# A change to a kernel

A Trainium2 kernel in Tile for eight cores. Each change is traced through the code before it is run; then its result is given, and at the end why.

## The inputs

From the reference program:

~~~python
D_MODEL = 2048
BATCH = 1
SEQ = 256
DEPTH = 1
GRID_W = 64
CTX_LEN = 256
HEAD_DIM = 128
N_Q_HEADS = 16
N_KV_HEADS = 4
Q_PER_KV = N_Q_HEADS // N_KV_HEADS
ATTN_WIDTH = N_Q_HEADS * HEAD_DIM
KV_WIDTH = N_KV_HEADS * HEAD_DIM
N_FOURIER_GROUPS = 4
FOURIER_GROUP_DIM = 256
FOURIER_WIDTH = N_FOURIER_GROUPS * FOURIER_GROUP_DIM
N_BRANCHES = 2
Q_END = ATTN_WIDTH
K_END = Q_END + KV_WIDTH
V_END = K_END + KV_WIDTH
F_END = V_END + FOURIER_WIDTH
IN_WIDTH = F_END + N_BRANCHES * D_MODEL
D_FF = 4 * D_MODEL
N_MOD = 6
Q_BLOCK = 128
ROPE_THETA = 10000.0
ROPE_AXIS_PAIRS = HEAD_DIM // 4
EPS = 1e-6
kernel_name = 'hybrid_gqa_fnet_adaln_prefix_block'
_drawn_inputs = setup_float32
def setup_float32(seed: int = 0) -> dict:
    key = jax.random.key(0)
    ks = jax.random.split(key, 17)
    def nrm(k, shape, scale):
        return jax.random.normal(k, shape, dtype=jnp.float32) * scale
    return {
        'x': nrm(ks[0], (BATCH, SEQ, D_MODEL), 1.0),
        'c': nrm(ks[1], (BATCH, D_MODEL), 1.0),
        'ctx': nrm(ks[2], (BATCH, CTX_LEN, D_MODEL), 1.0),
        'c_ctx': nrm(ks[3], (D_MODEL,), 1.0),
        'w_ada': nrm(ks[4], (DEPTH, D_MODEL, N_MOD * D_MODEL), 0.5 * D_MODEL ** -0.5),
        'b_ada': nrm(ks[5], (DEPTH, N_MOD * D_MODEL), 0.02),
        'norm1_g': 1.0 + nrm(ks[6], (DEPTH, D_MODEL), 0.02),
        'w_in': nrm(ks[7], (DEPTH, D_MODEL, IN_WIDTH), D_MODEL ** -0.5),
        'q_norm_g': 1.0 + nrm(ks[8], (DEPTH, HEAD_DIM), 0.02),
        'k_norm_g': 1.0 + nrm(ks[9], (DEPTH, HEAD_DIM), 0.02),
        'w_attn_o': nrm(ks[10], (DEPTH, ATTN_WIDTH, D_MODEL), ATTN_WIDTH ** -0.5),
        'w_fourier': nrm(ks[11], (DEPTH, FOURIER_WIDTH, D_MODEL), FOURIER_WIDTH ** -0.5),
        'w_out': nrm(ks[12], (DEPTH, D_MODEL, D_MODEL), D_MODEL ** -0.5),
        'norm2_g': 1.0 + nrm(ks[13], (DEPTH, D_MODEL), 0.02),
        'w1': nrm(ks[14], (DEPTH, D_MODEL, D_FF), D_MODEL ** -0.5),
        'w2': nrm(ks[15], (DEPTH, D_FF, D_MODEL), D_FF ** -0.5),
        'final_norm_g': 1.0 + nrm(ks[16], (D_MODEL,), 0.02),
    }
def setup_float32(seed=0):
    import zlib
    import numpy as np
    out = dict(_drawn_inputs(seed))
    spreads = {}
    factors = {'ctx': 6.324,
     'norm1_g': 8.0,
     'q_norm_g': 8.0,
     'k_norm_g': 8.0,
     'norm2_g': 5.904,
     'final_norm_g': 2.914}
    for name, (base, spread) in spreads.items():
        noise = np.random.default_rng([zlib.crc32(name.encode()), seed]).standard_normal(out[name].shape)
        drawn = base * np.exp(spread * noise) if base else spread * noise
        out[name] = jnp.asarray(drawn.astype(out[name].dtype))
    for name, factor in factors.items():
        out[name] = (out[name] * factor).astype(out[name].dtype)
    return out
def setup_inputs():
    return {k: jnp.asarray(v).astype(jnp.bfloat16) for k, v in setup_float32(0).items()}
~~~

## The kernel

This version passes the check below.

~~~python
import numpy as np
import concourse.bass as bass
from concourse import mybir
from concourse.libnrt import PhysicalAddress, get_dma_mask_from_physical, logical_to_physical_core_id
AX = ("core_a", "core_b", "hbm")
BF = mybir.dt.bfloat16
F16 = mybir.dt.float16
F32 = mybir.dt.float32
ACTF = mybir.ActivationFunctionType
OP = mybir.AluOpType
EPS = 1e-6
def input_shard_spec():
    return {
        "x": (None, None, AX),
        "ctx": (None, None, AX),
        "norm1_g": (None, AX),
        "norm2_g": (None, AX),
        "final_norm_g": (AX,),
        "w_attn_o": (None, None, AX),
        "w_fourier": (None, None, AX),
        "w_out": (None, None, AX),
        "w1": (None, None, AX),
        "w2": (None, AX, None),
    }
def _tables():
    p = np.arange(128)
    ident = np.eye(128)
    perm = np.zeros((128, 128))
    for i in range(64):
        perm[2 * i + 1, 2 * i] = -1.0
        perm[2 * i, 2 * i + 1] = 1.0
    inv = 1.0 / (10000.0 ** (np.arange(32) / 32.0))
    t = np.arange(256)
    ang = np.concatenate([(t // 64)[:, None] * inv, (t % 64)[:, None] * inv], axis=1)
    cos = np.repeat(np.cos(ang), 2, axis=1).T
    sin = np.repeat(np.sin(ang), 2, axis=1).T
    th = 2.0 * np.pi * ((t[:, None] * t[None, :]) % 256) / 256.0
    C, S = np.cos(th) / 16.0, np.sin(th) / 16.0
    seq = np.concatenate([C, S], axis=1)[0:128]
    a = np.concatenate([ident, perm], axis=1).astype(np.float16)
    ex = np.zeros((128, 2, 4))
    ex[:, 0] = [-0.5, 1.0, 0.0, 1.0]
    ex[:, 1] = [0.0, 0.0, 1.0, -1.0]
    b = np.concatenate([cos, sin], axis=1).astype(np.float16)
    return a, ex.reshape(128, 8).astype(np.float32), b, seq.astype(np.float16)
def _target(arm, r):
    ph = logical_to_physical_core_id(arm.logical - arm.logical % 8 + r, arm.node_id_4)
    pa = PhysicalAddress.from_phys(ph, node_id=arm.node_id_4)
    return dict(pid=pa.pnc, routing_id=pa.rid, dma_engine_mask=get_dma_mask_from_physical(int(arm) % 128, ph))
def kernel(tc, ins, outs):
    nc = tc.nc
    G = [list(range(8))]
    ET = mybir.EngineType
    SYNC = mybir.DependencyInfo(mybir.DependencyClass.Sync, mybir.DependencyReason.DATA)
    pid = nc.sync.partition_id()
    out = outs[0]
    ta, tex, tb, tseq = [nc.inline_tensor(t, name=f"tab{i}") for i, t in enumerate(_tables())]
    def kt(ap):
        return ap.rearrange("(t p) c -> p t c", p=128)
    def after(inst, *others):
        for o in others:
            tc.add_manual_dep(inst.ins, o.ins.name, SYNC, reason="pace")
        return inst
    with (
        tc.sbuf_pool(name="sb", bufs=1) as sb,
        tc.sbuf_pool(name="wk", bufs=2) as wk,
        tc.psum_pool(name="ps", bufs=8) as psp,
        tc.manual_schedule(engines={ET.PE, ET.SP, ET.Pool, ET.DVE, ET.Activation}),
    ):
        eps_t = sb.tile([128, 1], F32, name="eps_t")
        nc.vector.memset(eps_t[:], EPS)
        eps2k = sb.tile([128, 1], F32, name="eps2k")
        nc.vector.memset(eps2k[:], 2048 * EPS)
        one_t = sb.tile([128, 1], F32, name="one_t")
        nc.vector.memset(one_t[:], 1.0)
        ones = sb.tile([128, 128], BF, name="ones")
        nc.vector.memset(ones[:], 1.0 / 128)
        one8 = sb.tile([8, 128], BF, name="one8")
        nc.vector.memset(one8[:], 1.0)
        def power(dst, src, scale, ex, tmp, n=128):
            nc.scalar.activation(out=tmp, in_=src, func=ACTF.Ln, scale=scale, bias=eps_t[0:n])
            nc.scalar.activation(out=dst, in_=tmp, func=ACTF.Exp, scale=ex)
        def ps():
            return psp.tile([128, 512], F32, name="ps")
        mm = nc.tensor.matmul
        buf = lambda shape, dt, name, tag=None: sb.tile(shape, dt, name=name, **({"tag": tag} if tag else {}))
        xs = buf([128, 4, 256], BF, "xs")
        cst = buf([128, 256], F16, "cst")
        ident, perm = cst[:, 0:128], cst[:, 128:256]
        rows = buf([32, 128], BF, "rows")
        rowsn = buf([8, 128], BF, "rowsn")
        rows6 = buf([6, 256], BF, "rows6")
        r128 = lambda ap: ap.rearrange("(t p) -> t p", p=128)
        nc.scalar.dma_start(out=xs[:, 0:2, :], in_=kt(ins["x"][0]))
        nc.scalar.dma_start(out=xs[:, 2:4, :], in_=kt(ins["ctx"][0]))
        nc.scalar.dma_start(out=cst[:], in_=ta[:, :])
        nc.gpsimd.dma_start(out=rows[0:16], in_=r128(ins["c"][0]))
        nc.gpsimd.dma_start(out=rows[16:32], in_=r128(ins["c_ctx"]))
        nc.scalar.add_instruction(mybir.InstLoadActFuncSet(name=nc.get_next_instruction_name(), act_func_set_id=6, engine=ET.Activation))
        wada1 = buf([128, 16, 512], BF, "wada1", "tA")
        bada = ins["b_ada"][0].rearrange("(s d) -> s d", s=6)
        wada = ins["w_ada"][0].rearrange("k (s d) -> k s d", s=6)
        col = pid * 256
        def load_ada1(s, h, *dep):
            after(nc.sync.dma_start(
                out=wada1[:, 8 * h:8 * h + 8, 256 * s:256 * s + 256],
                in_=kt(wada[1024 * h:1024 * h + 1024, s, bass.ds(col, 256)]),
            ), *dep)
        parpe = nc.tensor.partition_id() % 2
        load_ada1(0, 0)
        nc.sync.dma_start(out=rows6[:], in_=bada[:, bass.ds(col, 256)])
        nc.sync.dma_start(out=rowsn[0:2], in_=r128(ins["norm1_g"][0]))
        load_ada1(0, 1)
        win = ins["w_in"][0]
        kv = pid // 2
        par = pid % 2
        ssq_o, ssq_a = buf([128, 4], F32, "ssq_o"), buf([128, 8, 4], F32, "ssq_a")
        hx_o, hx_a = buf([128, 2, 256], F16, "hx_o"), buf([128, 4096], F16, "hx_a")
        hc_o, hc_a = buf([128, 2, 256], F16, "hc_o"), buf([128, 4128], F16, "hc_a")
        hx_v, hc_v = (b[:, 0:4096].rearrange("p (r j f) -> p r j f", r=8, j=2) for b in (hx_a, hc_a))
        kv_o, kv_a = buf([128, 2, 256], F16, "kv_o"), buf([128, 2, 2, 256], F16, "kv_a")
        fp_o, fp_a = buf([128, 2, 256], F16, "fp_o"), buf([128, 2, 256], F16, "fp_a")
        f_o, f_a = buf([128, 256], F16, "f_o"), buf([128, 8, 256], F16, "f_a")
        o_o = [buf([128, 256], F16, f"o_o{j}") for j in range(2)]
        o_b = buf([128, 4096], F16, "o_b")
        o_a = [o_b[:, 2048 * j:2048 * j + 2048].rearrange("p (r f) -> p r f", r=8) for j in range(2)]
        m_o = [buf([128, 256], F16, f"m_o{j}") for j in range(2)]
        m_a = [buf([128, 8, 256], F16, f"m_a{j}") for j in range(2)]
        h2_o = [buf([128, 256], BF, f"h2_o{j}") for j in range(2)]
        h2_a = [o_b[:, 2048 * j:2048 * j + 2048].bitcast(BF).rearrange("p (r f) -> p r f", r=8) for j in range(2)]
        sq2_o, sq2_a = buf([1, 256], BF, "sq2_o"), buf([8, 256], BF, "sq2_a")
        pt_v = [hx_a[:, 2048 * t:2048 * t + 2048].bitcast(BF).rearrange("p (r f) -> p r f", r=8) for t in range(2)]
        fin_o = buf([128, 2, 258], BF, "fin_o")
        nc.vector.memset(fin_o[:], 0.0)
        nc.vector.memset(hc_a[:, 4096:4128], 0.0)
        fin_v = hc_a[:].bitcast(BF).rearrange("p (t r f) -> p t r f", r=8, t=2)
        shared = [ssq_a, hx_a, hc_a, kv_a, fp_a, f_a, o_b, *m_a, sq2_a]
        with tc.collective(replica_groups=G, shared_outs=[t[:] for t in shared], sems=22) as cc:
            sems = list(cc.sems)
            ap = lambda t: t if isinstance(t, bass.AP) else t[:]
            def gather(dst, src, pat, how="repeat"):
                sem = sems.pop(0)
                dst, src = ap(dst), ap(src)
                inc = cc.remote_dma_broadcast_einops(dst, src, remote_sem=sem, **{how: pat})
                cc.wait_inc(sem, inc, acquire=[dst])
            def pair(moves):
                sem = sems.pop(0)
                n = 0
                for arm in tc.SwitchCoreId([ET.Pool]):
                    r = arm.logical % 8
                    xfers = []
                    for dst, own, mate in moves(r % 2):
                        for src, to, half in ((mate, r ^ 1, 0x00FF), (own, r, 0xFF00)):
                            t = _target(arm, to)
                            xfers.append(bass.RemoteDMATransfer(
                                src=src, dsts=[bass.Dst(dst, rid=t["routing_id"], pnc=t["pid"], write_sem=sem.sem)],
                                dma_engine_mask=t["dma_engine_mask"] & half))
                    n = 8 * len(xfers)
                    cc.remote_dma_fused(xfers)
                cc.wait_inc(sem, n, acquire=[m[0] for c in range(2) for m in moves(c)])
            sq4 = []
            for t in range(4):
                junk = wk.tile([128, 256], BF, name="junk", tag="h256")
                if t < 2:
                    sq4.append(nc.scalar.activation(out=junk[:], in_=xs[:, t, :], func=ACTF.Square, accum_out=ssq_o[:, t:t + 1]))
                else:
                    sq4.append(nc.vector.tensor_tensor_reduce(out=junk[:], in0=xs[:, t, :], in1=xs[:, t, :], op0=OP.mult, op1=OP.add,
                                                              scale=1.0, scalar=0.0, accum_out=ssq_o[:, t:t + 1]))
            load_ada1(1, 0, *sq4)
            load_ada1(1, 1)
            wq = buf([128, 16, 256], BF, "wq", "tB")
            nc.sync.dma_start(out=rowsn[2:4], in_=r128(ins["norm2_g"][0]))
            nc.sync.dma_start(out=rowsn[4:6], in_=r128(ins["final_norm_g"]))
            nc.sync.dma_start(out=rowsn[6:7], in_=r128(ins["q_norm_g"][0]))
            nc.sync.dma_start(out=rowsn[7:8], in_=r128(ins["k_norm_g"][0]))
            wqs = win.rearrange("(r j p) c -> p r j c", j=2, p=128)
            wq4 = wq[:].rearrange("p (r j) c -> p r j c", j=2)
            nc.sync.dma_start(out=wq4[:, :, 0, :], in_=wqs[:, :, 0, bass.ds(col, 256)])
            nc.sync.dma_start(out=wq4[:, 0:4, 1, :], in_=wqs[:, 0:4, 1, bass.ds(col, 256)])
            rope = buf([128, 512], F16, "rope")
            nc.sync.dma_start(out=rope[:], in_=tb[:, :])
            kvx = buf([128, 4], F32, "kvx")
            nc.sync.dma_start(out=kvx[:], in_=tex[:, bass.ds(par * 4, 4)])
            gather(ssq_a, ssq_o, "R p f -> S p R f")
            rp = ps()
            mm(rp[:, 0:32], lhsT=rows[:], rhs=ident[0:32, 0:32], start=True, stop=True)
            vec = buf([128, 52], F32, "vec")
            nc.vector.tensor_copy(vec[:, 0:32], rp[:, 0:32])
            th = buf([128, 32], F32, "th")
            nc.scalar.activation(out=th[:], in_=vec[:, 0:32], func=ACTF.Exp, scale=-1.0)
            nc.vector.tensor_scalar(out=th[:], in0=th[:], scalar1=1.0, scalar2=None, op0=OP.add)
            nc.vector.reciprocal(out=th[:], in_=th[:])
            sil = buf([128, 16, 2], F16, "sil")
            for i in range(2):
                nc.vector.tensor_tensor(out=sil[:, :, i], in0=th[:, 16 * i:16 * i + 16], in1=vec[:, 16 * i:16 * i + 16], op=OP.mult)
            xT = buf([128, 2, 256], F32, "xT")
            xtp = ps()
            for j in range(2):
                for t in range(2):
                    mm(xtp[:, 256 * j + 128 * t:256 * j + 128 * t + 128], lhsT=xs[:, t, 128 * j:128 * j + 128], rhs=ident,
                       start=True, stop=True)
            mp = ps()
            def mod1_part(s, h):
                for i in (2 * s, 2 * s + 1):
                    for k in range(8 * h, 8 * h + 8):
                        mm(mp[:, 2 * i:2 * i + 2], lhsT=wada1[:, k, 128 * i:128 * i + 128], rhs=sil[:, k, :],
                           start=(i == 0 and k == 0), stop=(k == 15), skip_group_check=True)
            mod1_part(0, 0)
            rst = buf([128, 4], F32, "rst")
            nc.vector.tensor_reduce(out=rst[:], in_=ssq_a[:].rearrange("p r f -> p f r"), axis=mybir.AxisListType.X, op=OP.add)
            power(rst[:], rst[:], 1.0 / 2048, -0.5, rst[:])
            dg = buf([128, 4, 128], F16, "dg")
            for t in range(4):
                nc.vector.tensor_scalar(out=dg[:, t, :], in0=ident, scalar1=rst[:, t:t + 1], scalar2=None, op0=OP.mult)
            xh = [[ps() for _ in range(2)] for _ in range(2)]
            for s in range(2):
                for j in range(2):
                    for t in range(2):
                        mm(xh[s][j][:, 128 * t:128 * t + 128],
                           lhsT=xs[:, 2 * s + t, 128 * j:128 * j + 128], rhs=dg[:, 2 * s + t, :], start=True, stop=True)
            mod1_part(0, 1)
            rp2 = ps()
            mm(rp2[:, 0:2], lhsT=rowsn[0:2], rhs=ident[0:2, 0:2], start=True, stop=True)
            for j in range(2):
                mm(rp2[:, 16 + 6 * j:22 + 6 * j], lhsT=rows6[:, 128 * j:128 * j + 128], rhs=ident[0:6, 0:6], start=True, stop=True)
            nc.vector.tensor_copy(vec[:, 32:34], rp2[:, 0:2])
            nc.vector.tensor_copy(vec[:, 40:52], rp2[:, 16:28])
            n1g, n2g, fg = vec[:, 32:34], vec[:, 34:36], vec[:, 36:38]
            qg, kg = vec[:, 38:39], vec[:, 39:40]
            b_v = vec[:, 40:52].rearrange("p (j s) -> p s j", j=2)
            mod1_part(1, 0)
            mod1_part(1, 1)
            mod1 = buf([128, 4, 2], F32, "mod1")
            for i in range(2):
                nc.vector.tensor_tensor(out=mod1[:, :, i].rearrange("p (s j) -> p s j", s=2),
                                        in0=mp[:, 0:8].rearrange("p (s j b) -> p s j b", b=2, j=2)[:, :, :, i],
                                        in1=b_v[:, 0:2, :], op=OP.add)
            g1s = buf([128, 2, 2], F32, "g1s")
            for i in range(2):
                nc.vector.scalar_tensor_tensor(out=g1s[:, i, :], in0=mod1[:, 2:4, i], scalar=1.0, in1=n1g, op0=OP.add, op1=OP.mult)
            def modulated(s, ho, *dep):
                a = nc.vector.tensor_scalar(out=ho[:, 0, :], in0=xh[s][0][:, 0:256], scalar1=g1s[:, s, 0:1], scalar2=mod1[:, 0, s:s + 1],
                                            op0=OP.mult, op1=OP.add)
                b = nc.scalar.activation(out=ho[:, 1, :], in_=xh[s][1][:, 0:256], func=ACTF.Identity,
                                         scale=g1s[:, s, 1:2], bias=mod1[:, 1, s:s + 1])
                return [after(a, *dep), after(b, *dep)]
            hxdone = modulated(0, hx_o)
            for j in range(2):
                gather(hx_v[:, :, j, :], hx_o[:, j, :], "R p f -> S p R f")
            hx = lambda k: hx_v[:, k // 2, k % 2, :]
            hc = lambda k: hc_v[:, k // 2, k % 2, :]
            after(nc.sync.dma_start(out=wq4[:, 4:8, 1, :], in_=wqs[:, 4:8, 1, bass.ds(col, 256)]), *hxdone)
            wkvu = buf([128, 4096], BF, "wkvu", "tC")
            wkv = wkvu[:, 0:2048].rearrange("p (k c) -> p k c", k=16)
            wu = wkvu[:, 2048:4096].rearrange("p (k c) -> p k c", k=8)
            nc.sync.dma_start(out=wkv, in_=kt(win[:, bass.ds(par * 512 + kv * 128 + 2048, 128)]))
            nc.vector.tensor_copy(xT[:].rearrange("p a b -> p (a b)"), xtp[:])
            warm = ps()
            for _ in range(7):
                mm(warm[:], lhsT=ident, rhs=wq[:, 0:2, :].rearrange("p a b -> p (a b)"), start=True, stop=True)
            def norm_sq(p, n):
                sq = wk.tile([128, 512], BF, name="sq", tag="h512", bufs=6)
                nc.scalar.activation(out=sq[:, 0:n], in_=p, func=ACTF.Square)
                return sq
            def norm_rs(sq, n, ex=-0.5):
                sp = ps()
                mm(sp[:, 0:n], lhsT=ones[:], rhs=sq[:, 0:n], start=True, stop=True)
                rs = wk.tile([128, 512], F32, name="rs", tag="f512")
                power(rs[:, 0:n], sp[:, 0:n], 1.0, ex, rs[:, 0:n])
                return rs
            def norm_qn(p, rs, n):
                qn = wk.tile([128, 512], F16, name="qn", tag="h512", bufs=6)
                nc.vector.tensor_tensor(out=qn[:, 0:n], in0=p, in1=rs[:, 0:n], op=OP.mult)
                return qn
            def rope_mm(qn, n, gi):
                rp_ = ps()
                mm(rp_[:, 0:n], lhsT=pmg[:, gi, :], rhs=qn[:, 0:n], start=True, stop=True)
                return rp_
            def rope_vec(qn, rp_, a, gi, dst):
                t1 = wk.tile([128, 256], F16, name="t1", tag="t1", bufs=4)
                t2 = wk.tile([128, 256], F16, name="t2", tag="t1", bufs=4)
                nc.vector.tensor_tensor(out=t1[:], in0=qn[:, a:a + 256], in1=cosg[:, gi, :], op=OP.mult)
                nc.vector.tensor_tensor(out=t2[:], in0=rp_[:, a:a + 256], in1=tabs[gi][1][:, 256:512], op=OP.mult)
                nc.vector.tensor_tensor(out=dst, in0=t1[:], in1=t2[:], op=OP.add)
            qT = buf([128, 2, 256], F16, "qT")
            qp = ps()
            qmm = []
            for h in range(2):
                for j in range(2):
                    for k in range(h, 16, 2):
                        qmm.append(mm(qp[:, 256 * j:256 * j + 256], lhsT=wq[:, k, 128 * j:128 * j + 128], rhs=hx(k),
                                   start=(k == 0 and j == 0), stop=(k == 15), skip_group_check=True))
            hcdone = modulated(1, hc_o, qmm[0])
            for j in range(2):
                gather(hc_v[:, :, j, :], hc_o[:, j, :], "R p f -> S p R f")
            after(nc.sync.dma_start(out=wu, in_=wqs[:, :, par, bass.ds(kv * 256 + 3072, 256)]), *hcdone)
            dseq = buf([128, 2, 512], F16, "dseq")
            nc.sync.dma_start(out=dseq[:, 0, :], in_=tseq[:, :])
            q_sq = norm_sq(qp[:], 512)
            rp3 = ps()
            mm(rp3[:, 0:8], lhsT=rowsn[:], rhs=ident[0:8, 0:8], start=True, stop=True)
            nc.vector.tensor_copy(vec[:, 34:40], rp3[:, 2:8])
            cosg = buf([128, 2, 256], F16, "cosg")
            pmg = buf([128, 2, 128], F16, "pmg")
            kvg = buf([128, 1], F32, "kvg")
            nc.vector.scalar_tensor_tensor(out=kvg[:], in0=kg, scalar=kvx[:, 1:2], in1=kvx[:, 2:3], op0=OP.mult, op1=OP.add)
            ropekv = buf([128, 512], F16, "ropekv")
            nc.vector.tensor_scalar(out=ropekv[:, 0:256], in0=rope[:, 0:256], scalar1=kvx[:, 1:2], scalar2=kvx[:, 2:3], op0=OP.mult, op1=OP.add)
            nc.vector.tensor_scalar(out=ropekv[:, 256:512], in0=rope[:, 256:512], scalar1=kvx[:, 1:2], scalar2=None, op0=OP.mult)
            tabs = ((qg, rope), (kvg[:], ropekv))
            for i, (g, tab) in enumerate(tabs):
                sc = 1.0 if i else 128.0 ** -0.5
                nc.vector.tensor_scalar(out=cosg[:, i, :], in0=tab[:, 0:256], scalar1=g, scalar2=sc, op0=OP.mult, op1=OP.mult)
                nc.vector.tensor_scalar(out=pmg[:, i, :], in0=perm, scalar1=g, scalar2=sc, op0=OP.mult, op1=OP.mult)
            def kv_proj(src):
                p = ps()
                for k in (*range(0, 16, 2), *range(1, 16, 2)):
                    mm(p[:, 0:256], lhsT=wkv[:, k, :], rhs=src(k), start=(k == 0), stop=(k == 15))
                return p
            kp = kv_proj(hx)
            k_sq = norm_sq(kp[:, 0:256], 256)
            q_rs = norm_rs(q_sq, 512)
            q_qn = norm_qn(qp[:], q_rs, 512)
            kcp = kv_proj(hc)
            k_rs = norm_rs(k_sq, 256, kvx[:, 0:1])
            kc_sq = norm_sq(kcp[:, 0:256], 256)
            q_rp = rope_mm(q_qn, 512, 0)
            U = buf([128, 2, 256], F16, "U")
            up = ps()
            def u_part(t):
                for R in range(8):
                    mm(up[:, 256 * t:256 * t + 256], lhsT=hx_v[:, R, parpe, 128 * t:128 * t + 128], rhs=wu[:, R, :],
                       start=(R == 0), stop=(R == 7))
            u_part(0)
            rope_vec(q_qn, q_rp, 0, 0, qT[:, 0, :])
            k_qn = norm_qn(kp[:, 0:256], k_rs, 256)
            kc_rs = norm_rs(kc_sq, 256, kvx[:, 0:1])
            k_rp = rope_mm(k_qn, 256, 1)
            rope_vec(k_qn, k_rp, 0, 1, kv_o[:, 0, :])
            nc.vector.tensor_copy(dseq[:, 1, 0:512:2], dseq[:, 0, 0:512:2])
            u_part(1)
            kvdone = nc.vector.scalar_tensor_tensor(out=kv_o[:, 1, :], in0=kcp[:, 0:256], scalar=kvg[:], in1=kc_rs[:, 0:256],
                                                    op0=OP.mult, op1=OP.mult)
            pair(lambda c: [(kv_a[:, c, :, :], kv_o[:], kv_o[:])])
            kT = kv_a[:, 0, :, :].rearrange("p a b -> p (a b)")
            wg = buf([128, 16, 512], BF, "wg", "tD")
            def load_wg(i, h, *dep):
                after(nc.sync.dma_start(out=wg[:, 8 * h:8 * h + 8, 256 * i:256 * i + 256],
                                        in_=kt(win[1024 * h:1024 * h + 1024, bass.ds(col + 4096 + 2048 * i, 256)])), *dep)
            load_wg(0, 0)
            load_wg(0, 1)
            wf = buf([128, 8, 256], BF, "wf")
            nc.sync.dma_start(out=wf[:, 0:4, :], in_=kt(ins["w_fourier"][0, 0:512]))
            load_wg(1, 0, kvdone)
            load_wg(1, 1)
            nc.sync.dma_start(out=wf[:, 4:8, :], in_=kt(ins["w_fourier"][0, 512:1024]))
            wao = buf([128, 16, 256], BF, "wao", "tE")
            def load_wao(h, *dep):
                after(nc.sync.dma_start(out=wao[:, 8 * h:8 * h + 8, :], in_=kt(ins["w_attn_o"][0, 1024 * h:1024 * h + 1024])), *dep)
            load_wao(0)
            gt = buf([128, 2, 512], F32, "gt")
            gps = [None, None]
            def gate_part(i, h, js=(0, 1)):
                if gps[i] is None:
                    gps[i] = ps()
                for j in js:
                    for k in range(8 * h, 8 * h + 8):
                        mm(gps[i][:, 256 * j:256 * j + 256], lhsT=wg[:, k, 256 * i + 128 * j:256 * i + 128 * j + 128], rhs=hx(k),
                           start=(h == 0 and j == 0 and k == 0), stop=(k == 15), skip_group_check=True)
            def sigmoid(i):
                ge = gt[:, i, :]
                nc.vector.tensor_scalar(out=ge, in0=gps[i][:], scalar1=-80.0, scalar2=None, op0=OP.max)
                nc.scalar.activation(out=ge, in_=ge, func=ACTF.Exp, scale=-1.0)
                nc.scalar.activation(out=ge, in_=ge, func=ACTF.Ln, bias=one_t[:])
                nc.scalar.activation(out=ge, in_=ge, func=ACTF.Exp, scale=-1.0)
            nc.vector.tensor_scalar(out=dseq[:, 1, 1:512:2], in0=dseq[:, 0, 1:512:2], scalar1=-1.0, scalar2=None, op0=OP.mult)
            rope_vec(q_qn, q_rp, 256, 0, qT[:, 1, :])
            dneg = buf([128, 2, 256], F16, "dneg")
            nc.vector.tensor_scalar(out=dneg[:], in0=dseq[:, :, 256:512], scalar1=-1.0, scalar2=None, op0=OP.mult)
            nc.scalar.copy(out=U[:].rearrange("p a b -> p (a b)"), in_=up[:])
            gate_part(0, 0, (0,))
            ab = buf([128, 2, 512], F16, "ab")
            for b in range(2):
                abp = ps()
                for t in range(2):
                    mm(abp[:], lhsT=U[:, t, 128 * b:128 * b + 128], rhs=dseq[:, t, :], start=(t == 0), stop=(t == 1))
                nc.scalar.copy(out=ab[:, b, :], in_=abp[:])
            V = buf([128, 4, 128], F16, "V")
            P, mx, dgs, sps = {}, {}, {}, {}
            PT = [wk.tile([128, 4, 256], F16, name="PT") for _ in range(2)]
            for i in range(4):
                hd, t = i // 2, i % 2
                sps[i] = ps()
                mm(sps[i][:], lhsT=qT[:, hd, 128 * t:128 * t + 128], rhs=kT, start=True, stop=True)
                if i == 1:
                    vp = ps()
                    for k in range(4):
                        mm(vp[:, 128 * k:128 * k + 128], lhsT=kv_a[:, 1, k // 2, 128 * (k % 2):128 * (k % 2) + 128], rhs=ident,
                           start=True, stop=True)
            fpp = ps()
            for c in range(2):
                for b in range(2):
                    mm(fpp[:, 256 * c:256 * c + 256], lhsT=dseq[:, b, 128 * c:128 * c + 128], rhs=ab[:, b, 0:256], start=(b == 0), stop=False)
                    mm(fpp[:, 256 * c:256 * c + 256], lhsT=dneg[:, b, 128 * c:128 * c + 128], rhs=ab[:, b, 256:512], start=False, stop=(b == 1))
            for i in range(4):
                mx[i] = wk.tile([128, 4], F32, name="mx", tag="mx", bufs=4)
                nc.vector.reduce_max(out=mx[i][:, 0:1], in_=sps[i][:], axis=mybir.AxisListType.X, negate=True)
                P[i] = wk.tile([128, 512], F16, name="P", tag="P", bufs=4)
                nc.scalar.activation(out=P[i][:], in_=sps[i][:], func=ACTF.Exp, bias=mx[i][:, 0:1], accum_out=mx[i][:, 1:2])
            nc.scalar.copy(out=V[:].rearrange("p a b -> p (a b)"), in_=vp[:])
            def row_scale(i):
                nc.vector.reciprocal(out=mx[i][:, 2:3], in_=mx[i][:, 1:2])
                dgs[i] = wk.tile([128, 128], F16, name="dgs", tag="dgs", bufs=4)
                nc.vector.tensor_scalar(out=dgs[i][:], in0=ident, scalar1=mx[i][:, 2:3], scalar2=None, op0=OP.mult)
            fpdone = nc.vector.tensor_copy(fp_o[:].rearrange("p a b -> p (a b)"), fpp[:])
            pair(lambda c: [(fp_a[:, c, :], fp_o[:, c, :], fp_o[:, 1 - c, :])])
            load_wao(1, fpdone)
            for i in range(4):
                row_scale(i)
            gate_part(0, 0, (1,))
            gate_part(0, 1, (0,))
            for i in range(4):
                hd, t = i // 2, i % 2
                tp = ps()
                for k in range(4):
                    mm(tp[:, 128 * k:128 * k + 128], lhsT=P[i][:, 128 * k:128 * k + 128], rhs=dgs[i][:], start=True, stop=True)
                cp = nc.scalar.copy if t else nc.vector.tensor_copy
                cp(out=PT[hd][:, :, 128 * t:128 * t + 128], in_=tp[:].rearrange("p (a b) -> p a b", a=4))
            nc.vector.tensor_tensor(out=f_o[:], in0=fp_a[:, 0, :], in1=fp_a[:, 1, :], op=OP.add)
            gather(f_a, f_o, "R p f -> S p R f")
            for hd in range(2):
                op_ = ps()
                for k in range(4):
                    mm(op_[:, 0:256], lhsT=V[:, k, :], rhs=PT[hd][:, k, :], start=(k == 0), stop=(k == 3))
                odone = (nc.vector.tensor_copy if hd else nc.scalar.copy)(out=o_o[hd][:], in_=op_[:, 0:256])
                gather(o_a[hd], o_o[hd], "R p f -> S p R f")
            gate_part(0, 1, (1,))
            wout = buf([128, 16, 256], BF, "wout", "tF")
            after(nc.sync.dma_start(out=wout[:], in_=kt(ins["w_out"][0])), odone)
            wada2 = {}
            def load_ada(s, *dep):
                wada2[s] = buf([128, 16, 256], BF, f"wada2_{s}", f"tada{4 if s == 5 else s}")
                for h in range(2):
                    load_ada_half(s, h, *(dep if h == 0 else ()))
            def load_ada_part(s, a, b, *dep):
                after(nc.sync.dma_start(out=wada2[s][:, a:b, :], in_=kt(wada[128 * a:128 * b, s, bass.ds(col, 256)])), *dep)
            def load_ada_half(s, h, *dep):
                load_ada_part(s, 8 * h, 8 * h + 8, *dep)
            load_ada(2)
            sigmoid(0)
            gate_part(1, 0)
            gate_part(1, 1)
            sigmoid(1)
            w1t = {}
            w1 = lambda k, n: w1t[k % 2, k // 8][:, (k // 2) % 4, 128 * n:128 * n + 128]
            w1src = ins["w1"][0].rearrange("(r j p) c -> p j r c", j=2, p=128)
            def load_w1(j, h, *dep):
                if (j, h) == (0, 0):
                    w1t[0, 0] = buf([128, 4, 1024], BF, "w1a")[:]
                elif (j, h) == (0, 1):
                    t = buf([128, 8, 1024], BF, "w1b", "tD")
                    w1t[0, 1], w1t[1, 0] = t[:, 0:4, :], t[:, 4:8, :]
                elif (j, h) == (1, 1):
                    w1t[1, 1] = buf([128, 4, 1024], BF, "w1d", "tada2")[:]
                load_w1c(j, h, 0, *dep)
                if (j, h) != (0, 0):
                    load_w1c(j, h, 1)
            def load_w1r(j, r, h, *dep):
                c = slice(512 * h, 512 * h + 512)
                after(nc.sync.dma_start(out=w1t[j, r // 4][:, r % 4:r % 4 + 1, c], in_=w1src[:, j, r:r + 1, c]), *dep)
            def load_w1c(j, h, c, *dep):
                after(nc.sync.dma_start(out=w1t[j, h][:, 2 * c:2 * c + 2, :], in_=w1src[:, j, 4 * h + 2 * c:4 * h + 2 * c + 2, :]), *dep)
            mdone = []
            for j in range(2):
                pf, pa = ps(), ps()
                for k in range(8):
                    mm(pf[:, 0:256], lhsT=wf[:, k, 128 * j:128 * j + 128], rhs=f_a[:, k, :], start=(k == 0), stop=(k == 7))
                for hd in range(2):
                    for R in range(8):
                        mm(pa[:, 0:256], lhsT=wao[:, 2 * R + hd, 128 * j:128 * j + 128], rhs=o_a[hd][:, R, :],
                           start=(hd == 0 and R == 0), stop=(hd == 1 and R == 7))
                mf = wk.tile([128, 256], F32, name="mf", tag="f256", bufs=3)
                ma = wk.tile([128, 256], F32, name="ma", tag="f256", bufs=3)
                nc.vector.tensor_tensor(out=mf[:], in0=gt[:, 1, 256 * j:256 * j + 256], in1=pf[:, 0:256], op=OP.mult)
                nc.vector.tensor_tensor(out=ma[:], in0=gt[:, 0, 256 * j:256 * j + 256], in1=pa[:, 0:256], op=OP.mult)
                mdone.append(nc.vector.tensor_tensor(out=m_o[j][:], in0=ma[:], in1=mf[:], op=OP.add))
                gather(m_a[j], m_o[j], "R p f -> S p R f")
            for s in (4, 3):
                wada2[s] = buf([128, 16, 256], BF, f"wada2_{s}", f"tada{s}")
            for q in range(4):
                load_ada_part(4, 4 * q, 4 * q + 4, mdone[min(q, 1)])
            load_ada_half(3, 0)
            load_ada_half(3, 1)
            mod2 = buf([128, 6, 2], F32, "mod2")
            def mod_part(s):
                p = ps()
                for j in range(2):
                    for k in range(16):
                        mm(p[:, j:j + 1], lhsT=wada2[s][:, k, 128 * j:128 * j + 128], rhs=sil[:, k, 0:1],
                           start=(k == 0), stop=(k == 15))
                nc.vector.tensor_tensor(out=mod2[:, s, :], in0=p[:, 0:2], in1=b_v[:, s, :], op=OP.add)
            def keep_warm(n):
                p = ps()
                for _ in range(n):
                    mm(p[:, 0:256], lhsT=ident, rhs=cst[:], start=True, stop=True)
            x1 = buf([128, 2, 256], F32, "x1")
            yp = [ps() for _ in range(2)]
            mod_part(2)
            for h in range(2):
                for j in range(2):
                    for R in range(8):
                        mm(yp[j][:, 0:256], lhsT=wout[:, 2 * R + h, 128 * j:128 * j + 128], rhs=m_a[h][:, R, :],
                           start=(h == 0 and R == 0), stop=(h == 1 and R == 7))
            s2 = []
            for j in range(2):
                nc.vector.scalar_tensor_tensor(out=x1[:, j, :], in0=yp[j][:, 0:256], scalar=mod2[:, 2, j:j + 1], in1=xT[:, j, :],
                                               op0=OP.mult, op1=OP.add)
                s2.append(wk.tile([128, 256], BF, name="s2", tag="h256"))
                s2done = nc.scalar.activation(out=s2[j][:], in_=x1[:, j, :], func=ACTF.Square)
            sqp = ps()
            for j in range(2):
                mm(sqp[0:1, 0:256], lhsT=ones[:, 0:1], rhs=s2[j][:], start=(j == 0), stop=(j == 1))
            sqdone = nc.scalar.copy(out=sq2_o[:], in_=sqp[0:1, 0:256])
            load_w1(0, 0, sqdone)
            load_w1r(0, 2, 0)
            load_w1r(0, 2, 1)
            load_w1r(0, 3, 0)
            gather(sq2_a, sq2_o, "R p f -> S (R p) f")
            mod_part(4)
            g2s = buf([128, 2], F32, "g2s")
            nc.vector.scalar_tensor_tensor(out=g2s[:], in0=mod2[:, 4, :], scalar=1.0, in1=n2g, op0=OP.add, op1=OP.mult)
            fgd = buf([128, 2, 128], BF, "fgd")
            for j in range(2):
                nc.vector.tensor_scalar(out=fgd[:, j, :], in0=ident, scalar1=fg[:, j:j + 1], scalar2=None, op0=OP.mult)
            fgrow = buf([128, 256], F32, "fgrow")
            fgp = ps()
            for j in range(2):
                mm(fgp[:, 128 * j:128 * j + 128], lhsT=ones[:], rhs=fgd[:, j, :], start=True, stop=True)
            nc.vector.tensor_scalar(out=fgrow[:], in0=fgp[:, 0:256], scalar1=128.0 * 2048.0 ** 0.5, scalar2=None, op0=OP.mult)
            x1h = buf([128, 2, 256], F16, "x1h")
            nc.vector.tensor_copy(x1h[:], x1[:])
            nc.vector.memset(fin_v[:, :, :, 256:258], 0.0)
            stp = ps()
            mm(stp[:, 0:256], lhsT=one8[:], rhs=sq2_a[:], start=True, stop=True)
            mod_part(3)
            rv = wk.tile([128, 256], F32, name="rv", tag="f256", bufs=3)
            keep_warm(11)
            power(rv[:], stp[:, 0:256], 1.0 / 16, -0.5, rv[:])
            def send_h2(j, a, b):
                hg = wk.tile([128, 256], F32, name="hg", tag="f256", bufs=3)
                nc.vector.scalar_tensor_tensor(out=hg[:, a:b], in0=x1[:, j, a:b], scalar=g2s[:, j:j + 1], in1=rv[:, a:b], op0=OP.mult, op1=OP.mult)
                done = nc.vector.tensor_scalar(out=h2_o[j][:, a:b], in0=hg[:, a:b], scalar1=mod2[:, 3, j:j + 1], scalar2=None, op0=OP.add)
                gather(h2_a[j][:, :, a:b], h2_o[j][:, a:b], "R p f -> S p R f")
                return done
            h2done = send_h2(0, 0, 128)
            load_w1r(0, 3, 1, h2done)
            send_h2(0, 128, 256)
            send_h2(1, 0, 256)
            load_w1(0, 1)
            load_w1(1, 0)
            load_w1(1, 1)
            w2t = [buf([128, 8, 512], BF, "w2b", "tB")[:], buf([128, 8, 512], BF, "w2c", "tC")[:]]
            w2A = buf([128, 16, 512], BF, "w2a", "tA")
            w2t += [w2A[:, 0:8], w2A[:, 8:16]]
            w2 = lambda k, d: w2t[d // 512][:, k, d % 512:d % 512 + 128]
            for c in range(4):
                nc.sync.dma_start(out=w2t[c], in_=kt(ins["w2"][0, :, 512 * c:512 * c + 512]))
            load_ada(5)
            zp = [ps() for _ in range(4)]
            z = lambda n: zp[n // 2][:, 256 * (n % 2):256 * (n % 2) + 256]
            for c in range(4):
                for a, b in ((0, 128), (128, 256)) if c == 0 else ((0, 256),):
                    for n in range(8):
                        for R in (2 * c, 2 * c + 1):
                            mm(z(n)[:, a:b], lhsT=w1(2 * R, n), rhs=h2_a[0][:, R, a:b],
                               start=(R == 0 and n % 2 == 0 and a == 0), stop=False, skip_group_check=True)
            act = buf([128, 8, 256], BF, "act")
            for c in range(3):
                for n in range(8):
                    for R in (2 * c, 2 * c + 1):
                        mm(z(n), lhsT=w1(2 * R + 1, n), rhs=h2_a[1][:, R, :], start=False, stop=False, skip_group_check=True)
            for n in range(8):
                for R in (6, 7):
                    mm(z(n), lhsT=w1(2 * R + 1, n), rhs=h2_a[1][:, R, :], start=False, stop=(R == 7), skip_group_check=True)
                if n % 2:
                    q = n // 2
                    zr = wk.tile([128, 512], F32, name="zr", tag="f512")
                    nc.scalar.activation(out=zr[:], in_=zp[q][:], func=ACTF.Relu)
                    nc.vector.tensor_tensor(out=act[:, 2 * q:2 * q + 2, :].rearrange("p a b -> p (a b)"), in0=zr[:], in1=zr[:], op=OP.mult)
            g2d = buf([128, 2, 128], F16, "g2d")
            pt_o = [buf([128, 8, 256], BF, f"pt_o{t}", "tE" if t else "tada3") for t in range(2)]
            ot = [buf([128, 8, 256], BF, f"ot{t}", "tF" if t else "tada2") for t in range(2)]
            tok = lambda t: slice(128 * t, 128 * t + 128)
            def product_part(p, t, S, ks):
                for j in range(2):
                    for k in ks:
                        mm(p[:, 128 * j:128 * j + 128], lhsT=w2(k, 256 * S + 128 * j), rhs=act[:, k, tok(t)],
                           start=(j == 0 and k == 0), stop=(k == 7), skip_group_check=True)
            def product_out(p, t, S):
                (nc.scalar.copy if S % 2 else nc.vector.tensor_copy)(out=pt_o[t][:, S, :], in_=p[:, 0:256])
            def product(t, S):
                p = ps()
                product_part(p, t, S, range(8))
                product_out(p, t, S)
            fin_sem = [sems.pop(0) for _ in range(3)]
            def finish(t):
                for j in range(2):
                    p = ps()
                    c = slice(128 * j, 128 * j + 128)
                    mm(p[:, 0:128], lhsT=x1h[:, j, tok(t)], rhs=ident, start=True, stop=False)
                    for R in range(8):
                        mm(p[:, 0:128], lhsT=pt_v[t][:, R, c], rhs=g2d[:, j, :], start=False, stop=(R == 7))
                    junk = wk.tile([128, 256], BF, name="junk2", tag="h256")
                    with nc.allow_low_precision(reason="the sum is rounded once, when it is stored"):
                        nc.scalar.activation(out=junk[:, 0:128], in_=p[:, 0:128], func=ACTF.Square, accum_out=fin_o[:, t, 256 + j:257 + j])
                    nc.vector.tensor_tensor(out=fin_o[:, t, c], in0=p[:, 0:128], in1=fgrow[:, c], op=OP.mult)
                    if t == 1 or j == 1:
                        send_fin(t, slice(128 * j if t else 0, 258 if j else 128), j == 1)
            def send_fin(t, c, last):
                for arm in tc.SwitchCoreId([ET.Pool]):
                    r = arm.logical % 8
                    to = _target(arm, 0)
                    assert to["dma_engine_mask"].bit_count() == (16 if r < 4 else 8)
                    cc.remote_dma(fin_v[:, t, r, c], fin_o[:, t, c], remote_sem=fin_sem[t], local_sem=fin_sem[2], **to)
                    n = to["dma_engine_mask"].bit_count()
                    if t == 1 and last:
                        cc.wait_inc(fin_sem[2], 3 * n, acquire_for_writing=[fin_o[:]], block_collective=True)
                    if r == 0 and last:
                        cc.wait_inc(fin_sem[t], 96 * (1 + t), acquire=[fin_v[:, t, :, :]])
            def inv_rms(t):
                fs = wk.tile([128, 1], F32, name="fs", tag="fs")
                nc.vector.tensor_reduce(out=fs[:], in_=fin_v[:, t, :, 256:258], axis=mybir.AxisListType.XY, op=OP.add)
                nc.scalar.activation(out=fs[:], in_=fs[:], func=ACTF.Ln, bias=eps2k[:])
                nc.scalar.activation(out=fs[:], in_=fs[:], func=ACTF.Exp, scale=-0.5)
                return fs
            def store(t, fs, a, b, on):
                o, v = ot[t][:, a:b, :], fin_v[:, t, a:b, 0:256]
                if on == "v":
                    nc.vector.tensor_scalar(out=o, in0=v, scalar1=fs[:], scalar2=None, op0=OP.mult)
                else:
                    nc.scalar.activation(out=o, in_=v, func=ACTF.Identity, scale=fs[:])
                nc.sync.dma_start(out=out[0, tok(t), 256 * a:256 * b], in_=o.rearrange("p r f -> p (r f)"))
            def half_product(S, j):
                c = slice(128 * j, 128 * j + 128)
                p = ps()
                for k in range(8):
                    mm(p[:, 0:128], lhsT=w2(k, 256 * S + 128 * j), rhs=act[:, k, tok(1)], start=(k == 0), stop=(k == 7))
                (nc.scalar.copy if S % 2 else nc.vector.tensor_copy)(out=pt_o[1][:, S, c], in_=p[:, 0:128])
            def send_half(j):
                c = slice(128 * j, 128 * j + 128)
                gather(pt_v[1][:, :, c], pt_o[1][:, :, c], "R p S f -> S p R f", how="rearrange")
            first = [ps() for _ in range(4)]
            for ks in (range(0, 4), range(4, 6), range(6, 8)):
                for S in range(4):
                    product_part(first[S], 0, S, ks)
            for S in range(4):
                product_out(first[S], 0, S)
            for S in range(4):
                half_product(S, 0)
            product(0, 4)
            product(0, 5)
            half_product(4, 0)
            half_product(5, 0)
            product(0, 6)
            product(0, 7)
            gather(pt_v[0], pt_o[0], "R p S f -> S p R f", how="rearrange")
            half_product(6, 0)
            half_product(7, 0)
            send_half(0)
            mod_part(5)
            for j in range(2):
                nc.vector.tensor_scalar(out=g2d[:, j, :], in0=ident, scalar1=mod2[:, 5, j:j + 1], scalar2=None, op0=OP.mult)
            for S in range(8):
                half_product(S, 1)
            send_half(1)
            finish(0)
            finish(1)
            fs0 = inv_rms(0)
            store(0, fs0, 0, 2, "v")
            store(0, fs0, 2, 3, "s")
            store(0, fs0, 3, 5, "v")
            fs1 = inv_rms(1)
            store(0, fs0, 5, 8, "v")
            store(1, fs1, 0, 2, "v")
            store(1, fs1, 2, 4, "s")
            store(1, fs1, 4, 8, "v")
~~~

## The check

Each version is built for the chip and then run in the instruction-level simulator with its race detector on. The run must end, and the outputs must be finite and agree with the reference within bounds. A version can fail by a data race, a semaphore race, a deadlock, NaN or inf, wrong values, a read of memory that it has not written, or a refusal by the build. The simulator fills memory that was never written with NaN and refuses most reads of bytes that still belong to an earlier tile. Tile gives a tile its slot at its first write; tiles of one tag take their slots in the order in which the code first writes them, while other ready work may be reordered; a deadlock over slots is found when the kernel is built.

## Change 1, to the kernel above

~~~diff
--- before.py
+++ after.py
@@ -116,8 +116,8 @@
         par = pid % 2
         ssq_o, ssq_a = buf([128, 4], F32, "ssq_o"), buf([128, 8, 4], F32, "ssq_a")
         hx_o, hx_a = buf([128, 2, 256], F16, "hx_o"), buf([128, 4096], F16, "hx_a")
-        hc_o, hc_a = buf([128, 2, 256], F16, "hc_o"), buf([128, 4128], F16, "hc_a")
-        hx_v, hc_v = (b[:, 0:4096].rearrange("p (r j f) -> p r j f", r=8, j=2) for b in (hx_a, hc_a))
+        hc_o, hc_a = buf([128, 2, 256], F16, "hc_o"), buf([128, 4096], F16, "hc_a")
+        hx_v, hc_v = (b[:].rearrange("p (r j f) -> p r j f", r=8, j=2) for b in (hx_a, hc_a))
         kv_o, kv_a = buf([128, 2, 256], F16, "kv_o"), buf([128, 2, 2, 256], F16, "kv_a")
         fp_o, fp_a = buf([128, 2, 256], F16, "fp_o"), buf([128, 2, 256], F16, "fp_a")
         f_o, f_a = buf([128, 256], F16, "f_o"), buf([128, 8, 256], F16, "f_a")
@@ -130,12 +130,12 @@
         h2_a = [o_b[:, 2048 * j:2048 * j + 2048].bitcast(BF).rearrange("p (r f) -> p r f", r=8) for j in range(2)]
         sq2_o, sq2_a = buf([1, 256], BF, "sq2_o"), buf([8, 256], BF, "sq2_a")
         pt_v = [hx_a[:, 2048 * t:2048 * t + 2048].bitcast(BF).rearrange("p (r f) -> p r f", r=8) for t in range(2)]
-        fin_o = buf([128, 2, 258], BF, "fin_o")
-        nc.vector.memset(fin_o[:], 0.0)
-        nc.vector.memset(hc_a[:, 4096:4128], 0.0)
+        fin_o = buf([128, 2, 256], BF, "fin_o")
+        fsq_o, fsq_a = buf([128, 2, 2], F32, "fsq_o"), buf([128, 2, 8, 2], F32, "fsq_a")
+        nc.vector.memset(fsq_a[:], 0.0)
         fin_v = hc_a[:].bitcast(BF).rearrange("p (t r f) -> p t r f", r=8, t=2)
-        shared = [ssq_a, hx_a, hc_a, kv_a, fp_a, f_a, o_b, *m_a, sq2_a]
-        with tc.collective(replica_groups=G, shared_outs=[t[:] for t in shared], sems=22) as cc:
+        shared = [ssq_a, hx_a, hc_a, kv_a, fp_a, f_a, o_b, *m_a, sq2_a, fsq_a]
+        with tc.collective(replica_groups=G, shared_outs=[t[:] for t in shared], sems=26) as cc:
             sems = list(cc.sems)
             ap = lambda t: t if isinstance(t, bass.AP) else t[:]
             def gather(dst, src, pat, how="repeat"):
@@ -539,7 +539,6 @@
             nc.vector.tensor_scalar(out=fgrow[:], in0=fgp[:, 0:256], scalar1=128.0 * 2048.0 ** 0.5, scalar2=None, op0=OP.mult)
             x1h = buf([128, 2, 256], F16, "x1h")
             nc.vector.tensor_copy(x1h[:], x1[:])
-            nc.vector.memset(fin_v[:, :, :, 256:258], 0.0)
             stp = ps()
             mm(stp[:, 0:256], lhsT=one8[:], rhs=sq2_a[:], start=True, stop=True)
             mod_part(3)
@@ -602,7 +601,9 @@
                 p = ps()
                 product_part(p, t, S, range(8))
                 product_out(p, t, S)
-            fin_sem = [sems.pop(0) for _ in range(3)]
+            fsq_sem = [sems.pop(0) for _ in range(2)]
+            fin_sem = [[sems.pop(0) for _ in range(2)] for _ in range(2)]
+            fin_done = sems.pop(0)
             def finish(t):
                 for j in range(2):
                     p = ps()
@@ -611,35 +612,35 @@
                     for R in range(8):
                         mm(p[:, 0:128], lhsT=pt_v[t][:, R, c], rhs=g2d[:, j, :], start=False, stop=(R == 7))
                     junk = wk.tile([128, 256], BF, name="junk2", tag="h256")
-                    with nc.allow_low_precision(reason="the sum is rounded once, when it is stored"):
-                        nc.scalar.activation(out=junk[:, 0:128], in_=p[:, 0:128], func=ACTF.Square, accum_out=fin_o[:, t, 256 + j:257 + j])
+                    nc.scalar.activation(out=junk[:, 0:128], in_=p[:, 0:128], func=ACTF.Square, accum_out=fsq_o[:, t, j:j + 1])
                     nc.vector.tensor_tensor(out=fin_o[:, t, c], in0=p[:, 0:128], in1=fgrow[:, c], op=OP.mult)
-                    if t == 1 or j == 1:
-                        send_fin(t, slice(128 * j if t else 0, 258 if j else 128), j == 1)
-            def send_fin(t, c, last):
+                    send_fin(t, j)
+            def send_fin(t, j):
+                c = slice(128 * j, 128 * j + 128)
                 for arm in tc.SwitchCoreId([ET.Pool]):
                     r = arm.logical % 8
                     to = _target(arm, 0)
-                    assert to["dma_engine_mask"].bit_count() == (16 if r < 4 else 8)
-                    cc.remote_dma(fin_v[:, t, r, c], fin_o[:, t, c], remote_sem=fin_sem[t], local_sem=fin_sem[2], **to)
                     n = to["dma_engine_mask"].bit_count()
-                    if t == 1 and last:
-                        cc.wait_inc(fin_sem[2], 3 * n, acquire_for_writing=[fin_o[:]], block_collective=True)
-                    if r == 0 and last:
-                        cc.wait_inc(fin_sem[t], 96 * (1 + t), acquire=[fin_v[:, t, :, :]])
+                    assert n == (16 if r < 4 else 8)
+                    if j == 1:
+                        cc.remote_dma(fsq_a[:, t, r, :], fsq_o[:, t, :], remote_sem=fsq_sem[t], local_sem=fin_done, **to)
+                    cc.remote_dma(fin_v[:, t, r, c], fin_o[:, t, c], remote_sem=fin_sem[t][r // 2 % 2], local_sem=fin_done, **to)
+                    if (t, j) == (1, 1):
+                        cc.wait_inc(fin_done, 6 * n, acquire_for_writing=[fin_o[:], fsq_o[:]], block_collective=True)
+                    if r == 0 and j == 1:
+                        cc.wait_inc(fsq_sem[t], 96, acquire=[fsq_a[:, t, :, :]])
+                        for g in range(2):
+                            cc.wait_inc(fin_sem[t][g], 96, acquire=[fin_v[:, t, 2 * g:2 * g + 2, :], fin_v[:, t, 2 * g + 4:2 * g + 6, :]])
             def inv_rms(t):
                 fs = wk.tile([128, 1], F32, name="fs", tag="fs")
-                nc.vector.tensor_reduce(out=fs[:], in_=fin_v[:, t, :, 256:258], axis=mybir.AxisListType.XY, op=OP.add)
+                nc.vector.tensor_reduce(out=fs[:], in_=fsq_a[:, t, :, :], axis=mybir.AxisListType.XY, op=OP.add)
                 nc.scalar.activation(out=fs[:], in_=fs[:], func=ACTF.Ln, bias=eps2k[:])
                 nc.scalar.activation(out=fs[:], in_=fs[:], func=ACTF.Exp, scale=-0.5)
                 return fs
-            def store(t, fs, a, b, on):
-                o, v = ot[t][:, a:b, :], fin_v[:, t, a:b, 0:256]
-                if on == "v":
-                    nc.vector.tensor_scalar(out=o, in0=v, scalar1=fs[:], scalar2=None, op0=OP.mult)
-                else:
-                    nc.scalar.activation(out=o, in_=v, func=ACTF.Identity, scale=fs[:])
-                nc.sync.dma_start(out=out[0, tok(t), 256 * a:256 * b], in_=o.rearrange("p r f -> p (r f)"))
+            def store(t, fs, a):
+                o, v = ot[t][:, a:a + 2, :], fin_v[:, t, a:a + 2, :]
+                nc.vector.tensor_scalar(out=o, in0=v, scalar1=fs[:], scalar2=None, op0=OP.mult)
+                nc.sync.dma_start(out=out[0, tok(t), 256 * a:256 * a + 512], in_=o.rearrange("p r f -> p (r f)"))
             def half_product(S, j):
                 c = slice(128 * j, 128 * j + 128)
                 p = ps()
@@ -676,11 +677,10 @@
             finish(0)
             finish(1)
             fs0 = inv_rms(0)
-            store(0, fs0, 0, 2, "v")
-            store(0, fs0, 2, 3, "s")
-            store(0, fs0, 3, 5, "v")
+            store(0, fs0, 0)
+            store(0, fs0, 4)
             fs1 = inv_rms(1)
-            store(0, fs0, 5, 8, "v")
-            store(1, fs1, 0, 2, "v")
-            store(1, fs1, 2, 4, "s")
-            store(1, fs1, 4, 8, "v")
+            store(0, fs0, 2)
+            store(0, fs0, 6)
+            for a in (0, 4, 2, 6):
+                store(1, fs1, a)
~~~

### Trace

1. The diff, hunk by hunk.
   - `hc_a` shrinks from 4128 to 4096 F16, and `hx_v, hc_v` view the whole buffers.
   - `fin_o` becomes `[128, 2, 256]`. Its memset and that of `hc_a[:, 4096:4128]` go. New F32 `fsq_o` `[128,2,2]` and `fsq_a` `[128,2,8,2]` appear, the latter zeroed and added to `shared`. `sems` goes from 22 to 26.
   - The memset of `fin_v[:, :, :, 256:258]` goes.
   - `fin_sem` becomes 2×2, with `fsq_sem` (2) and `fin_done` (1).
   - `finish`, `send_fin`: sums go to `fsq_o`, every (t, j) is sent, and waits are split by group.
   - `inv_rms` reads `fsq_a`; `store` handles two rows, on VectorE only; the final calls are reordered.

2. Shapes. `fin_v` is `hc_a[:].bitcast(BF).rearrange("p (t r f) -> p t r f", r=8, t=2)`. 4096 / 16 gives f = 256. `hc_v` needs 8·2·256 = 4096 elements. Both fit exactly, and `fin_v[:, t, r, c]` with c up to 256 stays inside row r; the last row (t=1, r=7) ends at 16·256 = 4096.

3. Semaphore supply. Pops before the new ones: ssq 1, hx 2, hc 2, two `pair` calls 2, f 1, o 2, m 2, sq2 1, `send_h2` 3, which is 16. New pops: 2 + 4 + 1 = 7, making 23. Then `gather(pt_v[0], ...)` 1 and `send_half` 2, making 26. This equals `sems=26`. The old count was 16 + 3 + 3 = 22, which matches its constant.

4. Do the wait values match the increments? Ranks 0–3 have n = 16, ranks 4–7 n = 8, as the assert states.
   - `fin_sem[t][r // 2 % 2]`: r = 0,1 → 0; 2,3 → 1; 4,5 → 0; 6,7 → 1. Group 0 receives 16+16+8+8 = 48 per j, and two j give 96. Group 1 is the same. The wait is 96.
   - `fsq_sem[t]`: one send per rank at j = 1, 4·16 + 4·8 = 96. The wait is 96.
   - `fin_done`, per core: (0,0) one send, (0,1) two, (1,0) one, (1,1) two, so six. The wait is `6 * n`, 96 or 48.
   
   Every wait is for the complete total of its semaphore, so no subset of increments can satisfy it. The Trainium skill's DMA page warns that transfers sharing a semaphore can fill an intermediate count; no intermediate count is waited on here.

5. Do the acquired regions match the senders? For g = 0: `fin_v[:, t, 0:2]` and `4:6`, rows of ranks 0, 1, 4, 5. For g = 1: `2:4` and `6:8`, ranks 2, 3, 6, 7. `store(t, fs, a)` with a = 0 or 4 reads group 0 rows, with a = 2 or 6 group 1 rows. `inv_rms(t)` reads `fsq_a[:, t]`, acquired whole. Each read on rank 0 has its acquire, traced in `finish` before the store.

6. Could a send read unwritten bytes now that `fin_o` is not zeroed? In `finish`, `fin_o[:, t, c]` is written by `tensor_tensor` before `send_fin(t, j)`, which sends the same c. `fsq_o[:, t, j:j + 1]` is written by `accum_out`; it is sent only at j = 1, when columns 0 and 1 are both written. The accumulator destination needs no seed: `ssq_o` and `mx` are used the same way, and the skill's ScalarE table page describes the accumulator as a sum of the results along the free dimension.

7. Other ranks run `inv_rms` and `store` although nothing is sent to them. Their `fsq_a` is 0 from the memset, so Ln sees `2048 * EPS` = 2.048e-3 and fs is about 22. Their `fin_v` holds the F16 `hc` values read as BF. All 4096 elements were written by the two hc gathers, so no uncovered tail remains for the removed memset to fill. A BF NaN or inf pattern would need an F16 exponent of all ones, which finite F16 values lack. Values near 50 have F16 exponent 20, becoming BF exponents 160–167, about 2^33 to 2^40; times 22 stays finite. The old columns 256:258 memset served the sums, now in zeroed `fsq_a`.

8. What ordering went with the removed `fin_v` memset? It was a local VectorE write over `hc_a` after the hc matmuls. Could a peer now write rank 0's `hc_a` while TensorE still reads it? The only local readers are `kv_proj(hc)`. Its result `kcp` feeds `kc_sq` and the op `kvdone`, hence `kv_o`, `kv_a`, scores and V, `o_o`, and the gather of `o_o` to all ranks. Peers' `m_o`, h2, `pt_o` and final sends follow from that gather. The data chain orders the remote writes after the reads without the memset.

9. Could a remote sum land before rank 0's memset of `fsq_a`? The memset precedes `tc.collective`, and `fsq_a` is in `shared_outs`, as `hc_a` with its own early memset was. Besides, later VectorE results from rank 0 reach all peers through the waited gathers before any final send. Ordered.

10. Cycles among the waits: rank 0 waits on Pool after its t = 0, j = 1 send. The increments need peers' `finish(0)`, which needs `pt_v[0]`, x1 and `g2d`. Rank 0 issued its `pt_v` gathers, both `send_half` included, before `finish(0)`. At (1,1) rank 0 issues both sends before waiting on `fin_done`. No wait needs a later rank 0 send. On VectorE, `store(0, fs0, 0)` and `4` precede the reduce for fs1, and nothing remote depends on these stores.

11. Operand legality. `tensor_reduce` takes F32 SBUF `[128, 8, 2]` over XY into `[128,1]` F32. `accum_out` is F32, so dropping `allow_low_precision` leaves no narrow sum. The remote transfer of `fsq_o[:, t, :]` is 128 × 8 bytes, F32 to F32. `store` is a VectorE `tensor_scalar` on BF SBUF with an F32 pointer scalar, as before. Rows 0–7 are all stored for both t.

12. Space. Rounding each tile to 32 bytes per partition, the old `sb` total is about 185,344 bytes: 16,384 each for tA and tD; 8,192 each for tB, tC, tE, tF, tada2, tada3, tada4, `w1a`, `hx_a` and `o_b`; `hc_a` 8,256; `fin_o` 1,056; the remainder smaller buffers. `wk` adds h512 6,144, f512, PT and P 4,096 each, f256 3,072, t1 2,048, h256 and dgs 1,024 each, mx 128, fs 64: 25,792. The total is 211,136 against about 212,800 (about 208 KiB). The change is −64 −32 +32 +128 = +64, giving 211,200, which leaves about 1,600. PSUM tiles are unchanged.

13. Weighing: no fault was found. The riskiest new access is the remote write into `fin_v` over `hc_a` without the intermediate memset, closed by the chain from `kvdone` through `gather(o_a[hd], o_o[hd], ...)`. The next is the split semaphore, closed by `remote_sem=fin_sem[t][r // 2 % 2]` summing to 96 per group. The forecast is a pass.

Verdict before the run: it passes the check (chance of passing: 88 in 100).

### Result

The version passed the check.

## Why change 1 passed

A near version read memory that it had not written, or went out of bounds:

~~~text
concourse.bass_interp.WorkerFailure: Worker process crashed during simulation: 2 (exit code 1), 3 (exit code 1), 4 (exit code 1), 5 (exit code 1), 6 (exit code 1), 7 (exit code 1), 8 (exit code 1)
Worker 2 raised RuntimeError: Attempt to read data for sbuf tensor fsq_a_160 (id: 42) accessed memory that's uninitialized
(The other workers' errors are in this exception's `raised`, and on stderr.)
~~~

From that version to this one:

~~~diff
--- before.py
+++ after.py
@@ -133,4 +133,5 @@
         fin_o = buf([128, 2, 256], BF, "fin_o")
         fsq_o, fsq_a = buf([128, 2, 2], F32, "fsq_o"), buf([128, 2, 8, 2], F32, "fsq_a")
+        nc.vector.memset(fsq_a[:], 0.0)
         fin_v = hc_a[:].bitcast(BF).rearrange("p (t r f) -> p t r f", r=8, t=2)
         shared = [ssq_a, hx_a, hc_a, kv_a, fp_a, f_a, o_b, *m_a, sq2_a, fsq_a]
~~~

The easiest break was the read of `fsq_a` away from rank 0. Every `cc.remote_dma(fsq_a[:, t, r, :], ...)` takes its target from `_target(arm, 0)`, so remote sums land only in rank 0's copy. But `inv_rms(t)` stands outside the switch, so all eight cores run `tensor_reduce(... in_=fsq_a[:, t, :, :])`. No arm delivers bytes to the other seven copies, and a declared count writes nothing.

`nc.vector.memset(fsq_a[:], 0.0)` supplies those bytes: all 2·8·2 values per partition are written on each core before the reduce. The near version differs only in lacking that line. Its message names `fsq_a_160` as uninitialized in worker 2 and lists workers 2 to 8 as crashed. Worker 1 is not listed; likely it is rank 0, whose copy the peers fill, though no line prints that numbering.

The deciding rule comes from the check and the message: a `tensor_reduce` that reads bytes never written is refused, even on a core whose result nobody needs. `fin_v` needs no memset there, because the two hc gathers write all 4096 elements of `hc_a` on every core. The other ranks' sums become 0 and `bias=eps2k[:]` keeps Ln finite.

On a chip. No chip run of this version is shown, and a pass in the simulator leaves that open.

The trace in hindsight. The forecast was right. Step 7 decided it: it saw that the other ranks run `inv_rms` with nothing sent to them and closed this with the memset, which the near run confirms.

Step 10 is false in "rank 0 waits on Pool after its t = 0, j = 1 send". Here the `cc.wait_inc` calls in `send_fin` without `block_collective=True` only declare counts; those acquired buffers' later readers wait. Only the `fin_done` call, with 6 sends, is a Pool wait.

The recounts agree: 26 semaphores, 96 per group, 211,200 bytes with about 1,600 left. The pass settles in the simulator the doubts of steps 8 and 9 about remote writes landing too early. Step 13 named other accesses as riskiest, and no run tests those alone.

To carry over. When remote results go to one core but every core runs the code that reads them, check that each other core's copy is fully written before that read.
